# A change to a kernel

A Trainium2 kernel in raw Bass. Each change is traced through the code before it is run; then its result is given, and at the end why.

## The inputs

From the reference program:

~~~python
D_MODEL = 1024
BATCH = 1
SEQ = 512
DEPTH = 2
DEC_BATCH = 8
DEC_SEQ = 8
PAST_LEN = 4096
PAGE_SIZE = 128
N_MIXERS = 2
N_A_LAYERS = (DEPTH + 1) // 2
N_B_LAYERS = DEPTH // 2
CHUNK = 128
D_GMLP = 3 * D_MODEL
G_A = 8
GW_A = D_GMLP // G_A
D_RNN = D_MODEL
H_B = 8
BW_B = D_RNN // H_B
CONV_W = 4
LRU_C = 8.0
D_FF = ((8 * D_MODEL + 3 * 256 - 1) // (3 * 256)) * 256
EPS = 1e-6
kernel_name = "hybrid_gmlp_rglru_decode_step"
_drawn_inputs = setup_inputs
def setup_inputs(seed: int = 0) -> dict:
    key = jax.random.key(seed)
    ks = jax.random.split(key, 24)
    f32 = jnp.float32
    nrm = lambda k, shape, scale: jax.random.normal(k, shape, f32) * scale
    u = jax.random.uniform(ks[20], (N_B_LAYERS, D_RNN), f32, 0.9, 0.999)
    s = u ** (1.0 / LRU_C)
    return {
        "x_prompt": nrm(ks[0], (BATCH, SEQ, D_MODEL), 1.0),
        "x_sample": nrm(ks[1], (DEC_BATCH, DEC_SEQ, D_MODEL), 1.0),
        "state_conv": nrm(ks[2], (N_B_LAYERS, DEC_BATCH, CONV_W - 1, D_RNN), 1.0),
        "state_h": nrm(ks[3], (N_B_LAYERS, DEC_BATCH, D_RNN), 1.0),
        "norm_gains": 1.0 + nrm(ks[4], (DEPTH, 4, D_MODEL), 0.02),
        "gm_w_in": nrm(ks[5], (N_A_LAYERS, D_MODEL, 2 * D_GMLP), D_MODEL ** -0.5),
        "gm_b_in": nrm(ks[6], (N_A_LAYERS, 2 * D_GMLP), 0.02),
        "gm_ln_g": 1.0 + nrm(ks[7], (N_A_LAYERS, D_GMLP), 0.02),
        "gm_ln_b": nrm(ks[8], (N_A_LAYERS, D_GMLP), 0.02),
        "gm_w_s": nrm(ks[9], (N_A_LAYERS, G_A, CHUNK, CHUNK), CHUNK ** -0.5),
        "gm_b_s": 1.0 + nrm(ks[10], (N_A_LAYERS, G_A, CHUNK), 0.02),
        "gm_w_out": nrm(ks[11], (N_A_LAYERS, D_GMLP, D_MODEL), D_GMLP ** -0.5),
        "rg_w_in": nrm(ks[12], (N_B_LAYERS, D_MODEL, 2 * D_RNN), D_MODEL ** -0.5),
        "rg_conv_w": nrm(ks[13], (N_B_LAYERS, CONV_W, D_RNN), CONV_W ** -0.5),
        "rg_conv_b": nrm(ks[14], (N_B_LAYERS, D_RNN), 0.02),
        "rg_w_a": nrm(ks[15], (N_B_LAYERS, H_B, BW_B, BW_B), BW_B ** -0.5),
        "rg_b_a": nrm(ks[16], (N_B_LAYERS, H_B, BW_B), 0.02),
        "rg_w_x": nrm(ks[17], (N_B_LAYERS, H_B, BW_B, BW_B), BW_B ** -0.5),
        "rg_b_x": nrm(ks[18], (N_B_LAYERS, H_B, BW_B), 0.02),
        "rg_lambda": jnp.log(s) - jnp.log1p(-s),
        "rg_w_out": nrm(ks[19], (N_B_LAYERS, D_RNN, D_MODEL), D_RNN ** -0.5),
        "ffn_w_in": nrm(ks[21], (DEPTH, D_MODEL, 2 * D_FF), D_MODEL ** -0.5),
        "ffn_w_out": nrm(ks[22], (DEPTH, D_FF, D_MODEL), D_FF ** -0.5),
    }
def setup_inputs(seed=0):
    import zlib
    import numpy as np
    out = dict(_drawn_inputs(seed))
    spreads = {}
    factors = {'gm_ln_g': 2.826, 'gm_ln_b': 2.882, 'gm_b_s': 3.103, 'rg_b_a': 8.0, 'rg_b_x': 7.645}
    for name, (base, spread) in spreads.items():
        noise = np.random.default_rng([zlib.crc32(name.encode()), seed]).standard_normal(out[name].shape)
        drawn = base * np.exp(spread * noise) if base else spread * noise
        out[name] = __import__('jax').numpy.asarray(drawn.astype(out[name].dtype))
    for name, factor in factors.items():
        out[name] = (out[name] * factor).astype(out[name].dtype)
    return out
~~~

## The kernel

This version passes the check below. Parts that the changes do not touch are left out, as marked.

~~~python
from contextlib import ExitStack
import concourse.bass as bass
from concourse import mybir
F32 = mybir.dt.float32
F32R = mybir.dt.float32r
ALU = mybir.AluOpType
ACT = mybir.ActivationFunctionType
P = 128
EPS = 1e-6
BANK = 512
def plan(D, DG, DFF):
    counts = [("V", DG // 384 * 4), ("U", DG // P), ("GO", 2 * (DG // 256)), ("FI0", 2 * DFF // P),
              ("FO0", 2 * 12), ("RI", 2 * D // P), ("RO", 2 * (D // 256)), ("FI1", 2 * DFF // P),
              ("FO1", 2 * 12)]
    base, slots = {}, []
    for name, n in counts:
        base[name] = len(slots)
# ... lines 18 to 21 left out
def trunk_kernel(nc, x_prompt, x_sample, state_conv, state_h, norm_gains,
# ... lines 23 to 26 left out
    _, T, D = x_prompt.shape
    NB, NS, _ = x_sample.shape
    TS = NB * NS
    TT = T + TS
    HT = TT // 2
    KD = D // P
    DG = gm_w_out.shape[1]
    DFF = ffn_w_out.shape[1]
    GRP = gm_w_s.shape[1]
    GW = DG // GRP
    FG = GW // P
    KF = DFF // P
    CW = rg_conv_w.shape[1]
    NC = T // P
    NT = NC + 1
    assert TS == 64 and D == 1024 and GW == 384 and KF == 22 and CW == 4
# ... lines 43 to 48 stand in the diff
        def sb(name, shape, dt=F32):
            return ctx.enter_context(nc.sbuf_tensor(name, shape, dt))
        def sem(name):
            return ctx.enter_context(nc.semaphore(name))
        xT = sb("xT", [P, KD, TT])
        hh = sb("hh", [P, KD, TT], F32R)
        hl = sb("hl", [P, KD, TT], F32R)
# ... lines 56 to 60 left out
        whi = sb("whi", [P, 4, 1024], F32R)
        wlo = sb("wlo", [P, 4, 1024], F32R)
        acc = sb("acc", [P, NT * P])
        tmp = sb("tmp", [P, 3, TT])
        rb = sb("rb", [P, TT])
        par = sb("par", [P, 152])
        hist = sb("hist", [P, KD, 32])
        ident = sb("ident", [P, P])
        ones = sb("ones", [P, P])
# ... lines 70 to 73 left out
        stats = sb("stats", [P, NT, GRP, 6])
        mv = sb("mv", [P, NT, 2])
        lnr = sb("lnr", [P, NT])
# ... lines 77 to 92 stand in the diff
            return ap2.unsqueeze(2).to_broadcast([ap2.shape[0], ap2.shape[1], n])
        def halves(ap2):
            return ap2.rearrange("p (h n) -> p h n", h=2)
        def pair(m, lo=0, hi=HT):
# ... lines 97 to 99 left out
        def yt(k):
            return yb[:, bass.ds(k * TT, TT)]
# ... lines 102 to 104 left out
        xin = [wide[0:(P if c < NC else TS), c * D:(c + 1) * D] for c in range(NT)]
# ... lines 106 to 123 left out
        def xbt(h):
            return wide[:, h * XB:h * XB + TT]
        def xc(h):
            return wide[:, XC0 + h * TT:XC0 + (h + 1) * TT]
# ... lines 128 to 131 left out
        def gain(layer, i, k):
            c = (layer * 4 + i) * KD + k
            return par[:, c:c + 1]
# ... lines 135 to 137 left out
        lo_ready = sem("weights_lo_ready")
        unit_done = sem("unit_done")
        pair_free = [sem(f"pair_free{m}") for m in range(4)]
        h_pair_used = sem("h_pair_used")
        a_hi = sem("wide_hi_ready")
        a_lo = sem("wide_lo_ready")
        h_hi = sem("h_hi_ready")
        h_lo = sem("h_lo_ready")
# ... lines 146 to 151 stand in the diff
        lnrow_landed = [sem("lnrow_landed0"), sem("lnrow_landed1")]
        v_stored = [sem("v_stored0"), sem("v_stored1")]
# ... lines 154 to 158 left out
        x_turned, x_ready = sem("x_turned"), sem("x_ready")
        ws_masked, ws_turned, ws_ready = sem("ws_masked"), sem("ws_turned"), sem("ws_ready")
        sq_ready, sq_added = sem("squares_ready"), sem("squares_added")
        tok_done, std_ready, diag_ready = sem("tok_done"), sem("std_ready"), sem("diag_ready")
        rtok_ready = sem("rtok_ready")
        bc_done, rb_ready = sem("bc_done"), sem("rb_ready")
        v_tile_done, z_evicted, z_act = sem("v_tile_done"), sem("z_evicted"), sem("z_activated")
        z_stats, var_ready, lnstd_ready, ln_ready = sem("z_stats"), sem("var_ready"), sem("lnstd_ready"), sem("lnr_ready")
        ln_half, ln_done = sem("ln_half"), sem("ln_done")
        mix_done = sem("mix_done")
# ... lines 169 to 175 stand in the diff
        hb_ready = sem("half_bias_ready")
# ... lines 177 to 189 stand in the diff
        for name, add in (("U", (GRP, GRP, GRP, DG // P)), ("GO", (2,) * 4), ("FI0", (KF // 2,) * 4),
                          ("FO0", (2,) * 4), ("RI", (8,) * 4), ("RO", (2,) * 4), ("FI1", (KF // 2,) * 4),
                          ("FO1", (2,) * 4)):
            free0[name] = list(count)
# ... lines 194 to 199 stand in the diff
        KO = {"GO": DG // P, "FO0": KF, "RO": KD, "FO1": KF}
        def out_units(name):
            k = KO[name]
# ... lines 203 to 225 stand in the diff
                at = (0, 32, 40, 48, 56)[j]
                src = v if j in (2, 3) else v.rearrange("w (k p) -> (w k) p", p=P)
                sp.dma_start(praw2[at:at + r], src).then_inc(par2_landed, 16)
            sp.dma_start(sraw[0:24], state_conv[0].rearrange("b w d -> (b w) d")).then_inc(par2_landed, 16)
# ... lines 230 to 239 stand in the diff
                                 rows(wv, 2 * P * j, 2, c0, GW)).then_inc(landed[slot(4 + j)], 16)
# ... lines 241 to 247 stand in the diff
                                     rows(w, 0, KD, cols[c], P)).then_inc(landed[slot(first + c)], 16)
            def out_phase(name, w):
                units = out_units(name)
# ... lines 251 to 257 stand in the diff
                                     rows(w, k * P, nk, c0, 4 * P)).then_inc(landed[slot(first + j)], 16)
            def ffn_col(i, c):
# ... lines 260 to 273 left out
            sp.wait_ge(so_copied, 1)
            st = wide[0:36, NT * D:(NT + 1) * D]
            sp.dma_start(p_conv[0, 0], st[0:3]).then_inc(out_stored, 16)
# ... lines 277 to 287 stand in the diff
        def _(pe):
            def mm(out, w, x, start, stop):
                return pe.matmul(out, w, x, start=start, stop=stop)
            def three(m, hi_w, lo_w, k, first, last):
                a, b = ps[:, 2 * m, 0:HT], ps[:, 2 * m + 1, 0:HT]
                mm(a, hi_w, hh[:, k, 0:HT], first, False)
                mm(b, hi_w, hh[:, k, HT:TT], first, False)
                mm(a, hi_w, hl[:, k, 0:HT], False, False)
                mm(b, hi_w, hl[:, k, HT:TT], False, False)
# ... lines 297 to 324 stand in the diff
                    pe.wait_ge(lo_ready, i * 4 + (n + 1))
# ... lines 326 to 335 stand in the diff
                                pe.wait_ge(z_evicted, i * NT + (NT * (g - 1) + t + 1))
                            r = P if t < NC else TS
                            o = ps[0:r, t, 0:GW]
                            c = slice(t * P, t * P + r)
                            mm(o, hh[:, k, c], wh, k == 0, False)
                            mm(o, hl[:, k, c], wh, False, False)
                            last = mm(o, hh[:, k, c], wl, False, k == KD - 1)
# ... lines 343 to 351 stand in the diff
            for g in range(GRP):
                at = 4 * BANK + BANK + g * P if g < 4 else 6 * BANK + g * P - 4 * P
                if g == 4:
                    pe.wait_ge(rb_ready, 1)
# ... lines 356 to 404 left out
                mix(x, x % FG, (x // FG) % 2, x // FG)
            def out_phase(name):
# ... lines 407 to 438 stand in the diff
                        if k == KD - 1:
                            last.then_inc(unit_done, 1)
# ... lines 441 to 469 left out
            first_tiles("RI")
            f0 = free0["RI"]
            for u in range(4, 9):
                tile_unit(base["RI"] + u, u % 4, f0[u % 4] + u // 4, False)
# ... lines 474 to 485 left out
                tile_unit(base["RI"] + u, e % 4, f0[e % 4] + e // 4, u == 15)
# ... lines 487 to 489 left out
            out_phase("FO1")
            for k in range(KD):
# ... lines 492 to 519 stand in the diff
                    if base[name] <= n < base[name] + 24 and (n - base[name]) % 12 >= 10:
                        return 512
# ... lines 522 to 538 stand in the diff
                return wide[:, k * TT:(k + nk) * TT]
            def wide_hi(name, s):
                units = out_units(name)
                j = s % len(units)
                k, nk = units[j]
# ... lines 544 to 549 left out
                at = 2 * (j % 4)
                act.activation(hh[:, at:at + nk, :].rearrange("p k n -> p (k n)"), source(name, k, nk),
                               ACT.Copy).then_inc(a_hi, 1)
            act.wait_ge(par1_turned, 1)
            act.activation(par[:, 0:88], ps[:, 0, 0:88], ACT.Copy).then_inc(par1_ready, 1)
            split_hi(0, 2 * GW)
# ... lines 556 to 566 stand in the diff
                for t in range(NT):
                    act.wait_ge(z_evicted, i * NT + (NT * g + t + 1))
# ... lines 569 to 608 left out
            def out_phase(name):
                units = out_units(name)
                per, q = len(units), NORM[name]
                for s in range(2 * per):
# ... lines 613 to 617 left out
                    if s % per == per - 1:
                        G = s // per
# ... lines 620 to 622 left out
                        for m in range(4):
# ... lines 624 to 643 stand in the diff
            def silu(name, i, c):
                act.wait_ge(pair_free[c], i + (free0[name][c] + 1))
# ... lines 646 to 668 left out
            first_tiles("RI", 1, 0)
# ... lines 670 to 677 left out
            act.wait_ge(sp_ready, 1)
            for h in range(KD):
                e = 9 + h
                act.wait_ge(gates_done, h + 1)
# ... lines 682 to 689 stand in the diff
                act.activation(halves(xbt(h)), pair(e % 4), ACT.Tanh, scale=0.5, bias=hbx[:, h:h + 1])\
# ... lines 691 to 700 stand in the diff
                y_gelu(v, 24 + v)
            out_phase("RO")
            ffn_in("FI1", 1, "FO1")
# ... lines 704 to 709 stand in the diff
                s = slot(n)
                dve.wait_ge(hi_ready, i * per + (n + 1))
                dve.tensor_tensor(wlo[:, s, 0:width], stage[:, s, 0:width], whi[:, s, 0:width].bitcast(F32),
                                  ALU.subtract).then_inc(lo_ready, 1)
            def width_of(n):
                for name in ("FO0", "FO1"):
# ... lines 716 to 729 stand in the diff
                dve.wait_ge(rtok_ready, q + 1)
                dve.tensor_tensor(diag.rearrange("p (c t) -> p c t", c=NT),
                                  ident[:, :].unsqueeze(1).to_broadcast([P, NT, P]),
                                  bc3(rtok[:, :], P), ALU.mult).then_inc(diag_ready, 1)
# ... lines 734 to 737 left out
            def wide_lo(name, s):
                units = out_units(name)
                j = s % len(units)
                k, nk = units[j]
                at = 2 * (j % 4)
                src0 = (GATE0 if name == "RO" else 0) + k * TT
                dve.wait_ge(a_hi, AB[name] + s + 1)
# ... lines 745 to 755 stand in the diff
                if k + 1 < KD:
                    x_tile(k + 1)
                if k < 2:
# ... lines 759 to 767 stand in the diff
                    if t < NC:
                        dve.wait_ge(v_tile_done, i * NC + (NC * g + t + 1))
                    else:
                        dve.wait_ge(unit_done, i * 4 + (4 * g + 4))
# ... lines 772 to 787 left out
            def softplus():
# ... lines 789 to 803 left out
                step(dve.tensor_scalar(w[1], w[4], 2.0 / 19, None, ALU.mult))
                for odd in range(17, 1, -2):
# ... lines 806 to 812 stand in the diff
            split_lo(5, 2 * GW)
# ... lines 814 to 877 left out
            for x in (DG // P - 2, DG // P - 1):
# ... lines 879 to 885 stand in the diff
                        split_lo(n + 2, width_of(n + 2))
                    if s + 2 < 2 * per:
                        wide_lo(name, s + 2)
                    if s % per == per - 1:
# ... lines 890 to 909 stand in the diff
            def ffn_evict(name, i, c, gated0, first=False):
                n = base[name] + c
                dve.wait_ge(unit_done, i * 4 + (n + 1))
# ... lines 913 to 938 left out
            first_tiles("RI", (0, 3), 1, 0)
            n0, f0 = base["RI"], free0["RI"]
            def conv(u):
                dve.wait_ge(tap0, u + 1)
                xs = xc(u)[:, T:TT].rearrange("p (b t) -> p b t", b=NB)
                for w in range(1, CW):
# ... lines 945 to 950 left out
                        dve.wait_ge(tap_chain, 5 * u + 2 * w - 2)
# ... lines 952 to 964 stand in the diff
            def y_evict(v, e):
                dve.wait_ge(unit_done, n0 + 8 + v + 1)
# ... lines 967 to 984 left out
            for h in range(KD):
                e = 9 + KD + h
                dve.wait_ge(pair_free[e % 4], f0[e % 4] + e // 4 + 1)
# ... lines 988 to 1000 stand in the diff
            out_phase("RO")
# ... lines 1002 to 1013 stand in the diff
            pool.wait_ge(consts, 1)
            pool.affine_select(out=ident[:, :], in_=ident[:, :], compare_op=ALU.not_equal, fill=1.0,
                               base=0, pattern=[[-1, P]], channel_multiplier=1).then_inc(consts, 1)
# ... lines 1017 to 1046 left out
                    gate_u(c, i)
            with pool.Fori(0, GRP // 2 - 1) as i:
# ... lines 1049 to 1055 stand in the diff
                with pool.Fori(0, KF // 2) as i:
                    for c in range(2):
                        pool.wait_ge(f_act, i * 2 + (KF * layer + c + 1))
                        pool.wait_ge(pair_free[2 + c], i + (free0[name][2 + c] + 1))
# ... lines 1060 to 1092 left out
            with_root(1)
            for h in range(KD):
# ... lines 1095 to 1106 stand in the diff
                if h:
                    gate_h(h - 1)
# ... lines 1109 to 1115 stand in the diff
        "ffn_w_in", "ffn_w_out"]
def kernel(**inputs):
# ... lines 1118 to 1122 left out
    B, T, D = shape["x_prompt"]
    NBS, TSS, _ = shape["x_sample"]
    L, _, W, _ = shape["state_conv"]
# ... lines 1126 to 1138 left out
~~~

## The check

Each version is built for the chip and then run in the instruction-level simulator with its race detector on. The run must end, and the outputs must be finite and agree with the reference within bounds. A version can fail by a data race, a semaphore race, a deadlock, NaN or inf, wrong values, a read of memory that it has not written, or a refusal by the build. The simulator fills memory that was never written with NaN and refuses most reads of bytes that still belong to an earlier tile.

## Change 1, to the kernel above

~~~diff
--- before.py
+++ after.py
@@ -43,6 +43,8 @@
     base, slot_of = plan(D, DG, DFF)
     def slot(n):
         return slot_of[n]
+    def slot_free(n):
+        return n - 2 if base["U"] <= n < base["GO"] + 3 else n - 3
     def landings(n):
         return sum(s == slot_of[n] for s in slot_of[:n + 1])
     with ExitStack() as ctx:
@@ -77,16 +79,19 @@
         std = sb("std", [P, NT])
         rtok = sb("rtok", [P, NT])
         epsc = sb("epsc", [P, 1])
+        std_early = sb("std_early", [P, 1])
         sout = sb("sout", [P, KD, 36])
         hba = sb("hba", [P, KD])
         hbx = sb("hbx", [P, KD])
         sp2 = sb("sp2", [P, KD])
+        spm4 = sb("spm4", [P, KD])
         spw = sb("spw", [P, 5, KD])
         s8 = sb("s8", [P, 2, NB])
         ps = ctx.enter_context(nc.psum_tensor("ps", [P, 8, BANK], F32))
         wideA = wide[:, :]
         psf = ps[:, :, :].rearrange("p b n -> p (b n)")
-        TOK = ps[:, 7, 64:64 + NT]
+        def TOK(q):
+            return ps[:, 0, HT:HT + NT] if q % 2 else ps[:, 7, HT:HT + NT]
         BC = psf[:, 6 * BANK:6 * BANK + TT]
         diag = tmp[:, :, :].rearrange("p a n -> p (a n)")[:, 0:NT * P]
         def bc3(ap2, n):
@@ -146,6 +151,7 @@
         par1_landed = sem("par1_landed")
         par2_landed = sem("par2_landed")
         x_landed = sem("x_landed")
+        xs_landed = sem("x_sample_landed")
         ws_landed = sem("ws_landed")
         brow_landed = sem("brow_landed")
         bs_landed = sem("bs_landed")
@@ -169,7 +175,7 @@
         u_act = sem("u_activated")
         gated = sem("gated")
         y_tile_done, y_sq = sem("y_tile_done"), sem("y_squared")
-        t_ready, res_ready = sem("t_ready"), sem("residual_ready")
+        t_ready, x0_ready, res_ready = sem("t_ready"), sem("residual0_ready"), sem("residual_ready")
         f_act = sem("g_activated")
         ffn_gated = sem("ffn_gated")
         sp_chain, sp_exp, sp_ready = sem("sp_chain"), sem("sp_exp"), sem("sp_ready")
@@ -177,13 +183,15 @@
         pads_ready = sem("pads_ready")
         tap0, tap_chain, conv_done, tails = sem("tap0"), sem("tap_chain"), sem("conv_done"), sem("tails_saved")
         t2_ready, p1_ready = sem("t2_ready"), sem("p1_ready")
-        sqrt_ready, onep, rec_ready = sem("sqrt_ready"), sem("onep_ready"), sem("rec_ready")
+        a_ready, sqrt_ready = sem("a_ready"), sem("sqrt_ready")
         p1s_ready, b_ready, seq_ready = sem("p1s_ready"), sem("b_ready"), sem("sequences_ready")
         pool_chain = sem("pool_chain")
         scanned, rg_gated = sem("scanned"), sem("rg_gated")
         y_act = sem("y_activated")
         gates_done = sem("gates_done")
-        out_turned, out_copied, out_stored = sem("out_turned"), sem("out_copied"), sem("out_stored")
+        x_last = [sem("x_last_even"), sem("x_last_odd")]
+        out_turned, out_stored = sem("out_turned"), sem("out_stored")
+        out_act, out_dve = sem("out_copied_by_act"), sem("out_copied_by_dve")
         so_turned, so_copied = sem("so_turned"), sem("so_copied")
         free0 = {}
         count = [0, 0, 0, 0]
@@ -194,6 +202,7 @@
             count = [a + b for a, b in zip(count, add)]
         free0["END"] = list(count)
         NORM = {"V": 0, "GO": 1, "FI0": 2, "FO0": 3, "RI": 4, "RO": 5, "FI1": 6, "FO1": 7}
+        pair3_used = {1: free0["FI0"][3], 3: free0["RI"][3], 5: free0["FI1"][3], 7: free0["END"][3]}
         HSET = {"V": 0, "FI0": 1, "RI": 2, "FI1": 3}
         USED = {"GO": 0, "FO0": 1, "RO": 2, "FO1": 3}
         AB = {"GO": 0, "FO0": 24, "RO": 48, "FO1": 56}
@@ -203,23 +212,31 @@
             if k % 4 == 0:
                 return [(j, 2) for j in range(0, k, 2)]
             return [(j, 2) for j in range(0, k - 2, 2)] + [(k - 2, 1), (k - 1, 1)]
+        OUT_BANK = [0, 1, 2, 3, 6, 4, 5, 7, 0, 1]
+        def out_by_act(b):
+            return b < NT or b % 2 == 1
+        def out_tile(b):
+            hf, c = divmod(b, NT)
+            return xin[c][:, hf * 4 * P:(hf + 1) * 4 * P]
+        def out_bank(b):
+            return ps[0:P if b % NT < NC else TS, OUT_BANK[b], :]
         block = ctx.enter_context(nc.Block())
         @block.sync
         def _(sp):
             def load(n, src, width, shape, i=0, per=0):
                 dst = stage[:, slot(n), 0:width].rearrange("p (k c) -> p k c", c=shape)
-                if per or n >= 3:
-                    sp.wait_ge(lo_ready, i * per + (n - 2))
+                if n >= 4:
+                    sp.wait_ge(lo_ready, i * per + slot_free(n))
                 sp.dma_start(dst, src).then_inc(landed[slot(n)], 16)
             def rows(w, r0, nk, c0, width):
                 return w[r0:r0 + nk * P, bass.ds(c0, width)].rearrange("(k p) c -> p k c", p=P)
             sp.dma_start(praw1[0:64], norm_gains.rearrange("l i (k p) -> (l i k) p", p=P)).then_inc(par1_landed, 16)
             sp.dma_start(praw1[64:88], gm_b_in[0, 0:DG].rearrange("(k p) -> k p", p=P)).then_inc(par1_landed, 16)
+            sp.dma_start(xin[NC], x_sample.rearrange("b t d -> (b t) d")).then_inc(xs_landed, 16)
             for c in range(NC):
                 sp.dma_start(xin[c], x_prompt[0, c * P:(c + 1) * P, :]).then_inc(x_landed, 16)
-            sp.dma_start(xin[NC], x_sample.rearrange("b t d -> (b t) d")).then_inc(x_landed, 16)
             wv = gm_w_in[0]
-            for n in range(3):
+            for n in range(4):
                 load(n, rows(wv, 2 * P * n, 2, DG, GW), 2 * GW, GW)
             sp.dma_start(brow, gm_b_in[0, DG:2 * DG].partition_broadcast(P)).then_inc(brow_landed, 16)
             for j, (v, r) in enumerate(((rg_conv_w[0], 32), (rg_conv_b, 8), (rg_b_a[0], 8), (rg_b_x[0], 8), (rg_lambda, 8))):
@@ -230,10 +247,9 @@
             sp.dma_start(sraw[24:32], state_h[0]).then_inc(par2_landed, 16)
             sp.dma_start(wraw, gm_w_s[0].rearrange("g t s -> t g s")).then_inc(ws_landed, 16)
             sp.dma_start(bsrow[:, :, :], gm_b_s[0].partition_broadcast(P)).then_inc(bs_landed, 16)
-            load(3, rows(wv, 2 * P * 3, 2, DG, GW), 2 * GW, GW)
             with sp.Fori(0, GRP - 1) as i:
                 c0 = sp.snap(i * GW + (DG + GW))
-                seen = [sp.snap(i * 4 + (4 + j - 2)) for j in range(4)]
+                seen = [sp.snap(i * 4 + slot_free(4 + j)) for j in range(4)]
                 for j in range(4):
                     sp.wait_ge(lo_ready, seen[j])
                     sp.dma_start(stage[:, slot(4 + j), 0:2 * GW].rearrange("p (k c) -> p k c", c=GW),
@@ -241,7 +257,7 @@
             def in_phase(first, w, col, iters, per):
                 with sp.Fori(0, iters) as i:
                     cols = [sp.snap(col(i, c)) for c in range(per)]
-                    seen = [sp.snap(i * per + (first + c - 2)) for c in range(per)]
+                    seen = [sp.snap(i * per + slot_free(first + c)) for c in range(per)]
                     for c in range(per):
                         sp.wait_ge(lo_ready, seen[c])
                         sp.dma_start(stage[:, slot(first + c), :].rearrange("p (k c) -> p k c", c=P),
@@ -251,7 +267,7 @@
                 first, per = base[name], len(units)
                 with sp.Fori(0, 2) as i:
                     c0 = sp.snap(i * (4 * P))
-                    seen = [sp.snap(i * per + (first + j - 2)) for j in range(per)]
+                    seen = [sp.snap(i * per + slot_free(first + j)) for j in range(per)]
                     for j, (k, nk) in enumerate(units):
                         sp.wait_ge(lo_ready, seen[j])
                         sp.dma_start(stage[:, slot(first + j), 0:nk * 4 * P].rearrange("p (k c) -> p k c", c=4 * P),
@@ -277,11 +293,13 @@
             sp.dma_start(s_conv[0].rearrange("b w d -> (b w) d"), st[3:27]).then_inc(out_stored, 16)
             sp.dma_start(p_h[0], st[27:28]).then_inc(out_stored, 16)
             sp.dma_start(s_h[0], st[28:36]).then_inc(out_stored, 16)
-            for c in range(NT):
-                sp.wait_ge(out_copied, (5 + c) if c < NC else 10)
+            for b in range(2 * NT):
+                hf, c = divmod(b, NT)
+                on_act = out_by_act(b)
+                sp.wait_ge(out_act if on_act else out_dve, sum(out_by_act(x) == on_act for x in range(b + 1)))
                 dst = y_prompt[0, c * P:(c + 1) * P, :] if c < NC else y_sample.rearrange("b t d -> (b t) d")
-                sp.dma_start(dst, xin[c]).then_inc(out_stored, 16)
-            sp.wait_ge(out_stored, 16 * (4 + NT))
+                sp.dma_start(dst[:, hf * 4 * P:(hf + 1) * 4 * P], out_tile(b)).then_inc(out_stored, 16)
+            sp.wait_ge(out_stored, 16 * (4 + 2 * NT))
             for b in range(2):
                 sp.wait_ge(v_stored[b], 16 * (GRP // 2))
         @block.tensor
@@ -297,28 +315,33 @@
                 mm(a, lo_w, hh[:, k, 0:HT], False, last)
                 return mm(b, lo_w, hh[:, k, HT:TT], False, last)
             def token_sums(q):
-                pe.wait_ge(sq_added, 9 * (q + 1))
                 for c in range(NT):
-                    last = mm(TOK[:, c:c + 1], acc[:, c * P:(c + 1) * P], ones[:, 0:1], True, True)
+                    if c in (0, 2):
+                        pe.wait_ge(sq_added, 8 * q + (7 if c == 0 else 8))
+                    last = mm(TOK(q)[:, c:c + 1], acc[:, c * P:(c + 1) * P], ones[:, 0:1], True, True)
                 last.then_inc(tok_done, 1)
             def spread(q):
                 pe.wait_ge(diag_ready, q + 1)
-                for c in range(NT):
-                    r = P if c < NC else TS
-                    last = mm(BC[:, c * P:c * P + r], ones[0:r, :], diag[0:r, c * P:c * P + r], True, True)
-                last.then_inc(bc_done, 1)
+                if q % 2:
+                    pe.wait_ge(pair_free[3], pair3_used[q])
+                mm(BC[:, 0:T], ones[:, :], diag[:, 0:T], True, True)
+                mm(BC[:, T:TT], ones[0:TS, :], diag[0:TS, T:TT], True, True).then_inc(bc_done, 1)
             pe.wait_ge(consts, 3)
             pe.wait_ge(par1_landed, 32)
             pe.transpose(ps[:, 0, 0:88], praw1, ident[0:88, 0:88]).then_inc(par1_turned, 1)
-            pe.wait_ge(x_landed, 16 * NT)
+            pe.wait_ge(xs_landed, 16)
             for k in range(KD):
-                if k >= 3:
-                    pe.wait_ge(x_ready, k - 2)
-                for c in range(NT):
-                    r = P if c < NC else TS
-                    at = 2 * BANK * (1 + k % 3) + c * P
-                    last = pe.transpose(psf[:, at:at + r], xin[c][:, k * P:(k + 1) * P], ident[0:r, 0:r])
+                last = pe.transpose(ps[:, 7, k * TS:(k + 1) * TS], xin[NC][:, k * P:(k + 1) * P], ident[0:TS, 0:TS])
+            last.then_inc(x_turned, 1)
+            pe.wait_ge(x_landed, 16 * NC)
+            def turn_x(k):
+                if k >= 2:
+                    pe.wait_ge(x_ready, k)
+                for c in range(NC):
+                    last = pe.transpose(ps[:, 5 + k % 2, c * P:(c + 1) * P], xin[c][:, k * P:(k + 1) * P], ident[:, :])
                 last.then_inc(x_turned, 1)
+            turn_x(0)
+            turn_x(1)
             def v_group(g, first, i=0):
                 for j in range(4):
                     n = 4 * g + j
@@ -326,10 +349,14 @@
                     for kk in range(2):
                         k = 2 * j + kk
                         if first:
+                            if k and k + 1 < KD:
+                                turn_x(k + 1)
                             pe.wait_ge(h_lo, k + 1)
                         wh = whi[:, slot(n), kk * GW:(kk + 1) * GW]
                         wl = wlo[:, slot(n), kk * GW:(kk + 1) * GW]
                         for t in range(NT):
+                            if k == KD - 1 and first and t == 3:
+                                token_sums(0)
                             if k == 0 and first and t == 0:
                                 pe.wait_ge(par1_ready, 1)
                             if k == 0 and not first:
@@ -343,9 +370,7 @@
                             if k == KD - 1 and t < NC:
                                 last.then_inc(v_tile_done, 1)
                     last.then_inc(unit_done, 1)
-            pe.wait_ge(x_ready, KD)
             v_group(0, True)
-            token_sums(0)
             v_group(1, False)
             spread(0)
             pe.wait_ge(ws_masked, 1)
@@ -407,32 +432,48 @@
                 units = out_units(name)
                 first, per = base[name], len(units)
                 with pe.Fori(0, 2) as i:
-                    for j, (k0, nk) in enumerate(units):
-                        n = first + j
-                        pe.wait_ge(lo_ready, i * per + (n + 1))
+                    def part(j, kk, m):
+                        k, at = units[j][0] + kk, kk * 4 * P + m * P
+                        return three(m, whi[:, slot(first + j), at:at + P], wlo[:, slot(first + j), at:at + P],
+                                     2 * (j % 4) + kk, k == 0, k == KO[name] - 1)
+                    for j in range(per - 2):
+                        pe.wait_ge(lo_ready, i * per + (first + j + 1))
                         pe.wait_ge(a_lo, i * per + (AB[name] + j + 1))
-                        for kk in range(nk):
-                            k = k0 + kk
+                        for kk in range(units[j][1]):
                             for m in range(4):
-                                if k == 0:
+                                if j == 0 and kk == 0:
                                     pe.wait_ge(pair_free[m], i + free0[name][m])
-                                at = kk * 4 * P + m * P
-                                last = three(m, whi[:, slot(n), at:at + P], wlo[:, slot(n), at:at + P],
-                                             2 * (j % 4) + kk, k == 0, k == KO[name] - 1)
-                                if k == KO[name] - 1 and m < 3:
-                                    last.then_inc(y_tile_done, 1)
+                                last = part(j, kk, m)
                         last.then_inc(unit_done, 1)
+                    pe.wait_ge(lo_ready, i * per + (first + per))
+                    pe.wait_ge(a_lo, i * per + (AB[name] + per))
+                    for m in range(4):
+                        for j in (per - 2, per - 1):
+                            for kk in range(units[j][1]):
+                                last = part(j, kk, m)
+                            if m == 3:
+                                last.then_inc(unit_done, 1)
+                        if m < 3:
+                            last.then_inc(y_tile_done, 1)
                 token_sums(NORM[name])
                 spread(NORM[name])
             def first_tiles(name):
                 n, q, h0 = base[name], NORM[name], KD * HSET[name]
+                def part(m, k):
+                    return three(m, whi[:, slot(n + m), k * P:(k + 1) * P], wlo[:, slot(n + m), k * P:(k + 1) * P],
+                                 k, k == 0, k == KD - 1)
+                pe.wait_ge(h_hi, h0 + 1)
                 for m in range(3):
                     pe.wait_ge(lo_ready, n + m + 1)
                     pe.wait_ge(pair_free[m], free0[name][m])
-                def part(m, k):
-                    return three(m, whi[:, slot(n + m), k * P:(k + 1) * P], wlo[:, slot(n + m), k * P:(k + 1) * P],
-                                 k, k == 0, k == KD - 1)
-                for k in range(KD):
+                    for w in (whi, wlo):
+                        for j in range(2):
+                            mm(ps[:, 2 * m + j, 0:HT], w[:, slot(n + m), 0:P], hh[:, 0, j * HT:(j + 1) * HT], w is whi, False)
+                pe.wait_ge(h_lo, h0 + 1)
+                for m in range(3):
+                    for j in range(2):
+                        mm(ps[:, 2 * m + j, 0:HT], whi[:, slot(n + m), 0:P], hl[:, 0, j * HT:(j + 1) * HT], False, False)
+                for k in range(1, KD):
                     pe.wait_ge(h_lo, h0 + k + 1)
                     for m in range(2):
                         last = part(m, k)
@@ -492,28 +533,24 @@
                 last = pe.transpose(ps[0:36, 4 + k // 4, (k % 4) * P:(k % 4 + 1) * P], sout[:, k, :], ident[:, :])
             last.then_inc(so_turned, 1)
             for k in range(KD):
-                pe.wait_ge(res_ready, KD * 3 + k + 1)
+                pe.wait_ge(x_last[k % 2], k // 2 + 1)
                 if k == 4:
                     pe.wait_ge(so_copied, 1)
-                for c in range(NC):
-                    last = pe.transpose(ps[:, c + 4 * (k // 4), (k % 4) * P:(k % 4 + 1) * P],
-                                        xT[:, k, c * P:(c + 1) * P], ident[:, :])
+                    pe.wait_ge(out_act, 2)
+                for c in range(NT):
+                    r = P if c < NC else TS
+                    last = pe.transpose(out_bank(c + NT * (k // 4))[:, (k % 4) * P:(k % 4 + 1) * P],
+                                        xT[:, k, c * P:c * P + r], ident[:, :])
                     if k % 4 == 3:
                         last.then_inc(out_turned, 1)
-            for hf in range(2):
-                pe.wait_ge(out_copied, 4 * hf + 1)
-                for k in range(4 * hf, 4 * hf + 4):
-                    last = pe.transpose(ps[0:TS, 4 * hf, (k % 4) * P:(k % 4 + 1) * P],
-                                        xT[:, k, T:TT], ident[:, :])
-                last.then_inc(out_turned, 1)
         @block.scalar
         def _(act):
             def split_hi(n, width=1024, i=0, per=0):
                 s = slot(n)
                 turns = {0: 0, 4: 1, 6: 2}[per]
                 act.wait_ge(landed[s], i * (16 * turns) + 16 * landings(n))
-                if per or n >= 3:
-                    act.wait_ge(unit_done, i * per + (n - 2))
+                if n >= 4:
+                    act.wait_ge(unit_done, i * per + slot_free(n))
                 act.activation(whi[:, s, 0:width], stage[:, s, 0:width], ACT.Copy).then_inc(hi_ready, 1)
             def width_of(n):
                 for name in ("FO0", "FO1"):
@@ -522,17 +559,24 @@
                 return 1024
             def std_of(q):
                 act.wait_ge(tok_done, q + 1)
-                act.activation(std[:, :], TOK, ACT.Sqrt, scale=1.0 / D, bias=epsc[:, 0:1]).then_inc(std_ready, 1)
+                act.activation(std[:, :], TOK(q), ACT.Sqrt, scale=1.0 / D, bias=epsc[:, 0:1]).then_inc(std_ready, 1)
             def rb_of(q):
                 act.wait_ge(bc_done, q + 1)
+                if q % 2:
+                    act.wait_ge(t_ready, KD * (q // 2) + 1)
                 act.activation(rb[:, :], BC, ACT.Copy).then_inc(rb_ready, 1)
             def square(q, r, src):
-                if r >= 3:
-                    act.wait_ge(sq_added, 9 * q + r - 1)
-                act.activation(tmp[:, r % 3, :], src, ACT.Square).then_inc(sq_ready, 1)
+                if r >= 4:
+                    act.wait_ge(sq_added, 8 * q + r - 3)
+                dst = tmp[:, r % 3, :] if r else acc[:, 0:TT]
+                if r < KD - 1:
+                    act.activation(halves(dst), src(0, 2), ACT.Square).then_inc(sq_ready, 1)
+                else:
+                    for j in range(2):
+                        act.activation(halves(dst)[:, j:j + 1, :], src(j, j + 1), ACT.Square).then_inc(sq_ready, 1)
             def h_tile(q, k, layer, i):
                 act.activation(hh[:, k, :], xT[:, k, :], ACT.Copy, scale=gain(layer, i, k)).then_inc(h_hi, 1)
-                square(q, k, xT[:, k, :])
+                square(q, k, lambda lo, hi: halves(xT[:, k, :])[:, lo:hi, :])
             def source(name, k, nk):
                 if name == "RO":
                     return wide[:, GATE0 + k * TT:GATE0 + (k + nk) * TT]
@@ -556,11 +600,10 @@
             split_hi(1, 2 * GW)
             act.wait_ge(par1_ready, 1)
             for k in range(KD):
-                act.wait_ge(x_ready, k + 1)
+                act.wait_ge(x_ready, k + 2)
                 h_tile(0, k, 0, 0)
-                if k == 4:
-                    split_hi(2, 2 * GW)
-            split_hi(3, 2 * GW)
+                if k in (2, 4):
+                    split_hi(1 + k // 2, 2 * GW)
             act.wait_ge(consts, 3)
             std_of(0)
             def v_gelu(g, i=0):
@@ -624,20 +667,23 @@
                             if m < 3:
                                 act.wait_ge(y_tile_done, 6 * USED[name] + 3 * G + m + 1)
                             else:
+                                if G:
+                                    act.activation(std_early[:, :], epsc[:, :], ACT.Sqrt)
                                 act.wait_ge(unit_done, n + 1)
+                            square(q, 4 * G + m, lambda lo, hi: ps[:, 2 * m + lo:2 * m + hi, 0:HT])
                             act.activation(halves(yt(4 * G + m)), pair(m), ACT.Copy).then_inc(pair_free[m], 1)
-                        for m in range(4):
-                            act.wait_ge(pair_free[m], free0[name][m] + G + 1)
-                            square(q, 4 * G + m, yt(4 * G + m))
                 std_of(q)
+                if base[name] + 2 * per < base["END"]:
+                    split_hi(base[name] + 2 * per + 2)
                 rb_of(q)
             def first_tiles(name, layer, i):
                 q, n = NORM[name], base[name]
                 for k in range(KD):
-                    act.wait_ge(res_ready, KD * (HSET[name] - 1) + k + 1)
+                    if k == 0:
+                        act.wait_ge(x0_ready, HSET[name])
+                    else:
+                        act.wait_ge(res_ready, (KD - 1) * (HSET[name] - 1) + k)
                     h_tile(q, k, layer, i)
-                    if k == 1:
-                        split_hi(n + 2)
                 std_of(q)
                 split_hi(n + 3)
                 rb_of(q)
@@ -682,8 +728,6 @@
                 act.activation(halves(yt(h)), pair(e % 4), ACT.Tanh, scale=0.5, bias=hba[:, h:h + 1])\
                    .then_inc(pair_free[e % 4], 1)
             for h in range(KD):
-                act.wait_ge(pair_free[(9 + h) % 4], f0[(9 + h) % 4] + (9 + h) // 4 + 1)
-                act.activation(yt(h), yt(h), ACT.Tanh, scale=sp2[:, h:h + 1], bias=sp2[:, h:h + 1]).then_inc(t2_ready, 1)
                 e = 9 + KD + h
                 act.wait_ge(gates_done, KD + h + 1)
                 act.wait_ge(tails, h + 1)
@@ -691,10 +735,17 @@
                    .then_inc(pair_free[e % 4], 1)
             for h in range(KD):
                 act.wait_ge(p1_ready, h + 1)
+                act.wait_ge(pair_free[(9 + h) % 4], f0[(9 + h) % 4] + (9 + h) // 4 + 1)
+                act.activation(xc(h), yt(h), ACT.Tanh, scale=sp2[:, h:h + 1], bias=sp2[:, h:h + 1]).then_inc(t2_ready, 1)
+                act.activation(yt(h), yt(h), ACT.Exp, scale=spm4[:, h:h + 1], bias=spm4[:, h:h + 1]).then_inc(a_ready, 1)
+                if h == 3:
+                    split_hi(n0 + 8 + 1 + 2)
+            for h in range(KD):
                 act.wait_ge(t2_ready, h + 1)
-                act.activation(xc(h), yt(h), ACT.Sqrt).then_inc(sqrt_ready, 1)
+                act.activation(xc(h), xc(h), ACT.Sqrt, scale=0.25).then_inc(sqrt_ready, 1)
             for v in range(1, KD):
-                split_hi(n0 + 8 + v + 2)
+                if v > 1:
+                    split_hi(n0 + 8 + v + 2)
                 if v == KD - 1:
                     wide_hi("RO", 0)
                     wide_hi("RO", 1)
@@ -704,6 +755,10 @@
             out_phase("FO1")
             act.wait_ge(so_turned, 1)
             act.activation(wide[0:36, NT * D:(NT + 1) * D], psf[0:36, 4 * BANK:6 * BANK], ACT.Copy).then_inc(so_copied, 1)
+            for b in range(2 * NT):
+                if out_by_act(b):
+                    act.wait_ge(out_turned, b + 1)
+                    act.activation(out_tile(b), out_bank(b), ACT.Copy).then_inc(out_act, 1)
         @block.vector
         def _(dve):
             def split_lo(n, width=1024, i=0, per=0):
@@ -716,14 +771,15 @@
                     if base[name] <= n < base[name] + 24 and (n - base[name]) % 12 >= 10:
                         return 512
                 return 1024
-            def clear_sums(q):
-                if q:
-                    dve.wait_ge(tok_done, q)
-                dve.memset(acc[:, :], 0.0).then_inc(sq_added, 1)
             def add_squares(q, r):
-                dve.wait_ge(sq_ready, 8 * q + r + 1)
-                dve.wait_ge(sq_added, 9 * q + r + 1)
-                dve.tensor_tensor(acc[:, 0:TT], acc[:, 0:TT], tmp[:, r % 3, :], ALU.add).then_inc(sq_added, 1)
+                if r == 0:
+                    return
+                if r >= 2:
+                    dve.wait_ge(sq_added, 8 * q + r - 1)
+                parts = [(0, TT)] if r < KD - 1 else [(0, HT), (HT, TT)]
+                for j, (lo, hi) in enumerate(parts):
+                    dve.wait_ge(sq_ready, 9 * q + r + j + 1)
+                    dve.tensor_tensor(acc[:, lo:hi], acc[:, lo:hi], tmp[:, r % 3, lo:hi], ALU.add).then_inc(sq_added, 1)
             def diag_of(q):
                 dve.wait_ge(std_ready, q + 1)
                 dve.reciprocal(rtok[:, :], std[:, :]).then_inc(rtok_ready, 1)
@@ -745,11 +801,12 @@
                 dve.tensor_tensor(hl[:, at:at + nk, :].rearrange("p k n -> p (k n)"), wide[:, src0:src0 + nk * TT],
                                   hh[:, at:at + nk, :].rearrange("p k n -> p (k n)").bitcast(F32),
                                   ALU.subtract).then_inc(a_lo, 1)
-            clear_sums(0)
+            dve.memset(acc[:, TT:NT * P], 0.0)
+            dve.wait_ge(x_turned, 1)
+            dve.tensor_copy(xT[:, :, T:TT], ps[:, 7, :].rearrange("p (k n) -> p k n", k=KD)).then_inc(x_ready, 1)
             def x_tile(k):
-                dve.wait_ge(x_turned, k + 1)
-                at = 2 * BANK * (1 + k % 3)
-                dve.tensor_copy(xT[:, k, :], psf[:, at:at + TT]).then_inc(x_ready, 1)
+                dve.wait_ge(x_turned, k + 2)
+                dve.tensor_copy(xT[:, k, 0:T], ps[:, 5 + k % 2, :]).then_inc(x_ready, 1)
             x_tile(0)
             dve.wait_ge(par1_ready, 1)
             for k in range(KD):
@@ -759,9 +816,8 @@
                     split_lo(k, 2 * GW)
                 h_low(k, 0, 0, 0)
                 add_squares(0, k)
-                if k == 4:
-                    split_lo(2, 2 * GW)
-            split_lo(3, 2 * GW)
+                if k in (2, 4):
+                    split_lo(1 + k // 2, 2 * GW)
             diag_of(0)
             def v_evict(g, i=0):
                 for t in range(NT):
@@ -806,7 +862,8 @@
                     step(dve.scalar_tensor_tensor(w[1], w[1], 2.0 / odd, w[4], ALU.add, ALU.mult))
                 step(dve.scalar_tensor_tensor(w[1], w[1], 2.0, w[3], ALU.add, ALU.mult))
                 step(dve.scalar_tensor_tensor(w[2], w[0], 0.0, w[1], ALU.max, ALU.add))
-                dve.tensor_scalar(sp2[:, :], w[2], 2.0, None, ALU.mult).then_inc(sp_ready, 1)
+                dve.tensor_scalar(sp2[:, :], w[2], 2.0, None, ALU.mult)
+                dve.tensor_scalar(spm4[:, :], w[2], -4.0, None, ALU.mult).then_inc(sp_ready, 1)
                 dve.tensor_scalar(hba[:, :], par[:, BA0:BA0 + KD], 0.5, None, ALU.mult)
                 dve.tensor_scalar(hbx[:, :], par[:, BX0:BX0 + KD], 0.5, None, ALU.mult).then_inc(hb_ready, 1)
             split_lo(4, 2 * GW)
@@ -879,7 +936,6 @@
                 mix_evict(x, x, x // FG)
             def out_phase(name):
                 per, q = len(out_units(name)), NORM[name]
-                clear_sums(q)
                 for s in range(2 * per):
                     n = base[name] + s
                     if n + 2 < base["END"]:
@@ -890,20 +946,24 @@
                         for m in range(4):
                             add_squares(q, 4 * (s // per) + m)
                 diag_of(q)
-                dve.wait_ge(rb_ready, q + 1)
-            def normed(k, layer, i):
-                dve.scalar_tensor_tensor(yt(k), yt(k), gain(layer, i, k), rb[:, :], ALU.mult, ALU.mult).then_inc(t_ready, 1)
+                if base[name] + 2 * per < base["END"]:
+                    split_lo(base[name] + 2 * per + 2)
+            def normed(q, k, layer, i, last=False):
+                if k < 2:
+                    dve.wait_ge(rb_ready if k else bc_done, q + 1)
+                dve.scalar_tensor_tensor(yt(k), yt(k), gain(layer, i, k), rb[:, :] if k else BC, ALU.mult, ALU.mult)\
+                   .then_inc(t_ready, 1)
+                if k == 0 or last and k % 2 == 0:
+                    dve.wait_ge(t_ready, KD * (q // 2) + k + 1)
+                    dve.tensor_tensor(xT[:, k, :], xT[:, k, :], yt(k), ALU.add).then_inc(x_last[0] if last else x0_ready, 1)
             def first_tiles(name, post, layer, i):
                 q, n = NORM[name], base[name]
-                normed(0, *post)
-                clear_sums(q)
+                normed(q - 1, 0, *post)
                 for k in range(KD):
                     if k + 1 < KD:
-                        normed(k + 1, *post)
+                        normed(q - 1, k + 1, *post)
                     h_low(k, q, layer, i)
                     add_squares(q, k)
-                    if k == 1:
-                        split_lo(n + 2)
                 diag_of(q)
                 split_lo(n + 3)
                 dve.wait_ge(rb_ready, q + 1)
@@ -952,13 +1012,9 @@
                     dve.scalar_tensor_tensor(xs, xb_s(u)[:, :, w:w + NS], tap, xs, ALU.mult, ALU.add)\
                        .then_inc(tap_chain if w < CW - 1 else conv_done, 1)
             def head(h):
-                dve.wait_ge(sqrt_ready, h + 1)
-                dve.tensor_scalar(yt(h), yt(h), 1.0, None, ALU.add).then_inc(onep, 1)
-                dve.wait_ge(onep, h + 1)
-                dve.reciprocal(yt(h), yt(h)).then_inc(rec_ready, 1)
-                dve.wait_ge(rec_ready, h + 1)
+                dve.wait_ge(a_ready, h + 1)
                 dve.wait_ge(p1s_ready, h + 1)
-                dve.tensor_tensor(xbt(h), xbt(h), yt(h), ALU.mult).then_inc(b_ready, 1)
+                dve.scalar_tensor_tensor(xbt(h), yt(h), 1.0, xbt(h), ALU.add, ALU.mult).then_inc(b_ready, 1)
             def scan(h):
                 dve.wait_ge(seq_ready, h + 1)
                 dve.tensor_tensor_scan(xc(h), yt(h), xbt(h), 0.0, ALU.mult, ALU.add).then_inc(scanned, 1)
@@ -988,13 +1044,15 @@
                 dve.scalar_tensor_tensor(xbt(h), xbt(h), 1.0, xc(h), ALU.add, ALU.mult).then_inc(p1_ready, 1)
             for v in range(1, KD):
                 split_lo(n0 + 8 + v + 2)
-                head(v - 1)
-                if v >= 2:
-                    scan(v - 2)
                 if v == KD - 1:
+                    head(KD - 2)
                     wide_lo("RO", 0)
                     wide_lo("RO", 1)
                 y_evict(v, 24 + v)
+                if v < KD - 1:
+                    head(v - 1)
+                if v >= 2:
+                    scan(v - 2)
             head(KD - 1)
             scan(KD - 2)
             scan(KD - 1)
@@ -1002,12 +1060,11 @@
             ffn_in("FI1", (1, 1), 1, "FO1")
             out_phase("FO1")
             for k in range(KD):
-                normed(k, 1, 3)
-            for b in range(10):
-                dve.wait_ge(out_turned, b + 1)
-                c, hf = (b % 4, b // 4) if b < 8 else (NC, b - 8)
-                r = P if c < NC else TS
-                dve.tensor_copy(xin[c][:, 512 * hf:512 * hf + 512], ps[0:r, (c % 4) + 4 * hf, :]).then_inc(out_copied, 1)
+                normed(NORM["FO1"], k, 1, 3, last=True)
+            for b in range(2 * NT):
+                if not out_by_act(b):
+                    dve.wait_ge(out_turned, b + 1)
+                    dve.tensor_copy(out_tile(b), out_bank(b)).then_inc(out_dve, 1)
         @block.gpsimd
         def _(pool):
             pool.memset(ident[:, :], 0.0).then_inc(consts, 1)
@@ -1049,7 +1106,7 @@
                 u_body(i)
             u_body(GRP // 2 - 1, last=True)
             def residual(n):
-                for k in range(KD):
+                for k in range(1, KD):
                     pool.wait_ge(t_ready, KD * n + k + 1)
                     pool.tensor_tensor(xT[:, k, :], xT[:, k, :], yt(k), ALU.add).then_inc(res_ready, 1)
             def ffn_gate(name, layer):
@@ -1095,12 +1152,10 @@
                 pool.wait_ge(b_ready, h + 1)
                 a0 = yt(h)[:, T:TT].rearrange("p (b t) -> p b t", b=NB)[:, :, 0]
                 b0 = xbt(h)[:, T:TT].rearrange("p (b t) -> p b t", b=NB)[:, :, 0]
-                pool.tensor_scalar(yt(h), yt(h), 2.0, -1.0, ALU.mult, ALU.add).then_inc(pool_chain, 1)
-                pool.wait_ge(pool_chain, 3 * h + 1)
                 pool.tensor_tensor(s8[:, h % 2, :], a0, hist[:, h, 24:32], ALU.mult).then_inc(pool_chain, 1)
-                pool.wait_ge(pool_chain, 3 * h + 2)
+                pool.wait_ge(pool_chain, 2 * h + 1)
                 pool.tensor_tensor(b0, b0, s8[:, h % 2, :], ALU.add).then_inc(pool_chain, 1)
-                pool.wait_ge(pool_chain, 3 * h + 3)
+                pool.wait_ge(pool_chain, 2 * h + 2)
                 pool.memset(a0, 0.0).then_inc(seq_ready, 1)
                 if h + 2 < KD:
                     with_root(h + 2)
@@ -1109,7 +1164,9 @@
             gate_h(KD - 1)
             residual(2)
             ffn_gate("FI1", 1)
-            residual(3)
+            for k in range(1, KD, 2):
+                pool.wait_ge(t_ready, KD * 3 + k + 1)
+                pool.tensor_tensor(xT[:, k, :], xT[:, k, :], yt(k), ALU.add).then_inc(x_last[1], 1)
 _INS = ["x_prompt", "x_sample", "state_conv", "state_h", "norm_gains",
         "gm_w_in", "gm_b_in", "gm_ln_g", "gm_ln_b", "gm_w_s", "gm_b_s", "gm_w_out",
         "rg_w_in", "rg_conv_w", "rg_conv_b", "rg_w_a", "rg_b_a", "rg_w_x", "rg_b_x", "rg_lambda", "rg_w_out",
~~~

### Trace

1. The diff in order.
 - `slot_free` replaces `n - 2`. New SBUF `std_early`, `spm4`. `TOK(q)` is bank 0 for odd q and bank 7 for even, columns 288..292.
 - Semaphores: `xs_landed`, `x0_ready`, `a_ready`, `x_last`, `out_act`, `out_dve`. `pair3_used`, `OUT_BANK` and output helpers.
 - SP: load waits, x_sample first, four V loads at once, ten output stores.
 - PE: `token_sums`, `spread`, interleaved `turn_x`, m-major last two units of `out_phase`, early k=0 matmuls in `first_tiles`, ten output tiles.
 - ACT: `rb_of` waits on `t_ready`, squares into `acc` at r=0 and straight from PSUM, Exp for a, output copies.
 - DVE: no `clear_sums`, new counts, `normed` reads BC at k=0, `head` shortened, reordered.
 - Pool: residuals skip k=0, the 2x-1 step is removed, odd last residuals.

2. Does `slot_free` release a slot early? `plan` is partly left out, but `turns = {0: 0, 4: 1, 6: 2}` fits four slots for V and three for U. Bases: U=32, GO=56, FI0=80. Unit 35 reuses unit 32's slot and needs count 33 = 35-2. Unit 56 needs 54 (after 53); unit 58 needs 56. Unit 59 takes slot 3, free since 31; unit 60 needs 57 = 60-3. Unit 4 needs 1. All agree.

3. Start-up, possible deadlock. `x_turned` is 1 after the sample and k+2 after `turn_x(k)`; `x_tile(k)` waits k+2. `turn_x(k)` waits `x_ready` k, the count after `x_tile(k-2)`, which frees bank 5+k%2. PE reaches `turn_x(2)` at k=1 after k=0 matmuls, which need `h_lo` 1 and `lo_ready` 1, both from DVE trip 0. At k=6 PE needs `lo_ready` 4; `split_lo(3)` runs in DVE trip 4, and `x_tile(7)` is asked for in trip 6. No cycle. Sample transposes fill 8*64 = 512 columns of bank 7.

4. Square counts. `sq_ready` rises 7+2 = 9 per q, `sq_added` 6+2 = 8. r=1 waits 9q+2, covering the square into `acc`. r=7 waits 9q+8 and 9q+9. `token_sums` waits 8q+7 for columns below 288 (c=0,1) and 8q+8 at c=2 (256..383). Square r=4 writes `tmp[1]`, read by add 1, and waits 8q+1. `acc[:, 576:640]` is zeroed once on DVE before its counted adds. The square at r=0 rewrites `acc` after ACT's own `tok_done` wait in the previous `std_of`. Closed.

5. `spread` as one 512-column matmul: sums over 128 rows give the same values, and bank 6 holds exactly 512 fp32. The 64-column tail is in bank 7. The Trainium skill's PSUM page limits one output to one bank; met. ACT may still copy pair 3 for odd q, but `pair_free[3]` at `pair3_used[q]` orders that. Odd TOK in bank 0: ACT's pair 0 copy precedes its r=7 square in its FIFO, so 8q+7 covers it.

6. `out_phase` on PE. The last two units wait for both operands. `split_hi(first+per-1)` needs only `first+per-4` units. At s=per-1 ACT needs `first+per-2`, which PE has signalled after unit per-3. Each pair still runs k ascending, with three `y_tile_done` per half. No cycle in the printed lines; the wait inside `wide_hi` is left out.

7. `first_tiles`: k=0 products hi*hh, lo*hh, then hi*hl, start only on hi*hh. `split_lo(base+2*per+2)` is now issued in the preceding `out_phase`, so `lo_ready` n+3 arrives. The remaining m=2 lines are left out.

8. Residual counts: `x0_ready` reaches HSET 1, 2, 3 after norms 1, 3, 5. `res_ready` rises seven per norm and is awaited at 7*(HSET-1)+k. They match.

9. Recurrence algebra. With t = tanh(s(y+1)), a = (1-t)/(1+t) = exp(-2s(y+1)); s = 2w, so `-4.0` is right. sqrt(t)/(1+t) equals sqrt(0.25t)*(1+a), which `scale=0.25` and `head` produce. ACT writes `xc(h)` after `p1_ready`. Pool's chain is now two increments per h, with waits 2h+1 and 2h+2. Values hold.

10. BC readers for odd q. DVE at k=0 waits `bc_done` and reads BC; ACT waits `t_ready` KD*(q//2)+1, then runs `act.activation(rb[:, :], BC, ACT.Copy)`, reading banks 6 and 7. DVE and ACT are thereby ordered. Which PE writes follow? In FI0, RI and FI1 the first tiles write banks 0..5, and the next bank 7 write follows squares that ACT issues after `rb_of`. What about FO1?

11. FO1, q=7. After `spread(7)` PE turns `sout` into banks 4 and 5, then at k=0 waits only `pe.wait_ge(x_last[k % 2], k // 2 + 1)`, i.e. `x_last[0] >= 1`. That increment comes from DVE: `normed(7, 0)` waits `bc_done` 8, writes `yt(0)` (`t_ready` 25), waits `t_ready`, adds into `xT[:, 0, :]`, increments. DVE's `rb_ready` wait stands only at k=1, after it. At c=4, k=0 PE writes `out_bank(4)`; `OUT_BANK[4]` is 6, so rows 0..63, columns 0..127 of bank 6.

12. Does anything order that write after ACT's read of BC? ACT starts on the same `t_ready` 25 and signals `rb_ready` 8. PE does not wait for `rb_ready` here, and its `so_copied` and `out_act` waits stand at k=4. The old version waited for Pool's residual, which came from `normed` after DVE's `rb_ready` wait; that chain is gone for k=0. The overlap is of actual bytes as well as of the bank. The PSUM page asks for semaphore guarding by bank and quadrant. Duration may let ACT finish first, but no semaphore path says so.

13. Rest of the tail: b=5,6 use banks 4,5 after `so_copied`; b=8,9 use banks 0,1 after `out_act` 2; bank 7 is first written at k=4, after `x_last[0] >= 3`, which follows `rb_ready`. These close. Only bank 6 is exposed.

14. Forecast: start-up, counts and algebra hold. The unordered pair is PE's k=0, c=4 transpose into bank 6 against ACT's final BC copy, a data race that a race detector should report.

Verdict before the run: it fails with a data race (chance of passing: 14 in 100).

### Result

The version failed with a data race.

~~~text
PsumBankConflict: PSUM bank conflict (core 0): PE WRITE(ps) and the earlier Activation READ(ps) both use PSUM bank 6, partitions 0-31, and nothing orders them: the earlier instruction is Activation instruction #640 and engine PE is only synchronized with Activation instructions through #639.
Prior Instruction I-8238 : ACT Activation wait:S[t_ready]>=25 out=[dt.float32@rb_set:[[576, 128], [1, 576]]] in=[dt.float32@ps_set+3072:[[4096, 128], [1, 576]], 0, 1, 0] func=ActivationFunctionType.Copy  update:S[rb_ready]++1
Current Instruction I-6780 :  PE Matmult out=[dt.float32@ps_set+3072:[[4096, 64], [1, 128]]] in=[dt.float32@ident_set:[[128, 128], [1, 128]], dt.float32@xT_set+512:[[4608, 128], [1, 64]]] start_tensor_calc=True stop_tensor_calc=True is_transpose=True tile_size=(128, 64) tile_position=(0, 0) 
~~~

## Trying a fix

Steps 11 and 12 found this: PE's I-6780 writes bank 6 while ACT's I-8238, released by `t_ready` 25, reads it, and `x_last[0]` 1 does not cover `rb_ready` 8. The turns need that count; DVE's k=0 order can stay.

~~~diff
--- before.py
+++ after.py
@@ -535,4 +535,6 @@
             for k in range(KD):
                 pe.wait_ge(x_last[k % 2], k // 2 + 1)
+                if k == 0:
+                    pe.wait_ge(rb_ready, NORM["FO1"] + 1)
                 if k == 4:
                     pe.wait_ge(so_copied, 1)
~~~

`rb_ready` rises once per norm, so 8 marks the end of ACT's last copy of BC, and every output turn comes after it. ACT's copy needs only `bc_done` 8 and `t_ready` 25, neither of which needs a later PE instruction, so no cycle forms. The bank 7 turn is covered too. The remaining risk is a fault in the output tail that this report hid, such as a bank reuse or a store count; those recount correctly. Chance of passing: 88 in 100.

The patched version passed the check.

The pass confirms that the wait for `rb_ready` 8 closes the reported pair and that no later fault trips the check; the patched version was not run on a chip. It cures the fault but adds more order than needed. "The turns need that count" is too wide: at k=0 only the c=4 turn writes bank 6. The turns c=0 to 3 lose their overlap with ACT's copy; the wait could stand just before c=4.

## Why change 1 failed

The PSUM skill page sets the rule: software must guard a PSUM bank and quadrant by semaphore across engines. Before the change, DVE waited for ACT's copy before any `normed`, so every residual that PE awaited lay behind that copy.

By the same page, a TensorE write overlapping a ScalarE read there raises `PSUM_COLLISION` and the read is mostly wrong; a transpose landing first would replace bytes that `rb` needs. A chip is open to harm whenever the copy runs late.

The trace in hindsight. Steps 11 and 12 decided it, and both hold. Step 13's claim that bank 6 alone is exposed recounts correctly. The pass of the patched version settles the doubts about start-up, square counts and the recurrence as far as the check goes. Step 2 infers the slot layout from `turns` because `plan` is partly left out; steps 6 and 7 leave the inside of `wide_hi` and the remaining m=2 lines open.

To carry over. When a change lets a second engine read a PSUM bank and hands the bank on through a semaphore from one reader, check that the next access to that bank and quadrant from another engine, here a TensorE write, is also ordered after the other reader's completion. A direct wait or a chain of semaphores will do.
